# A change to a kernel

A Trainium2 kernel in Tile for eight cores. Each change is traced through the code before it is run; then its result is given, and at the end why.

## The inputs

From the reference program:

~~~python
D_MODEL = 2048
BATCH = 1
SEQ = 256
DEPTH = 1
CHUNK = 64
D_MIX = D_MODEL
N_GROUPS = 4
GROUP_W = D_MIX // N_GROUPS
HEAD_DIM = 64
A_HEADS = GROUP_W // HEAD_DIM
A_HEAD_DIM = HEAD_DIM
A_LORA_W = 64
A_LORA_A = 64
A_LORA_G = 128
A_GN_EPS = A_HEAD_DIM * 1e-5
B_HEADS = GROUP_W // HEAD_DIM
B_HEAD_DIM = HEAD_DIM
IDX_HEADS = 4
IDX_DIM = 64
TOPK_MAX = 256
Q_BLOCK = 128
C_HEADS = GROUP_W // HEAD_DIM
C_HEAD_DIM = HEAD_DIM
LEFT_CHUNKS = 8
REL_CLIP = 256
D_HEADS = GROUP_W // HEAD_DIM
D_KEY_DIM = HEAD_DIM // 2
D_VAL_DIM = HEAD_DIM
RET_GN_EPS = 1e-5
D_FF = 256 * ((8 * D_MODEL // 3 + 255) // 256)
CONV_W = 3
LN_EPS = 1e-5
DEEPNORM_ALPHA = (2 * DEPTH) ** 0.25
DEEPNORM_BETA = (8 * DEPTH) ** -0.25
A_SPLITS = (GROUP_W, GROUP_W, GROUP_W, A_LORA_W, A_LORA_A, A_LORA_G)
B_SPLITS = (GROUP_W, B_HEAD_DIM, B_HEAD_DIM, IDX_HEADS * IDX_DIM, IDX_DIM, IDX_HEADS)
C_SPLITS = (GROUP_W, GROUP_W, GROUP_W)
A_COLS = sum(A_SPLITS)
B_COLS = sum(B_SPLITS)
def setup_float32(seed: int = 0) -> dict:
    key = jax.random.key(0)
    ks = iter(jax.random.split(key, 32))
    nrm = lambda shape, scale: jax.random.normal(next(ks), shape, F32) * scale
    L = DEPTH
    return {
        'x': nrm((BATCH, SEQ, D_MODEL), 1.0),
        'c': nrm((BATCH, D_MODEL), 1.0),
        'w_mod': nrm((L, D_MODEL, 6 * D_MODEL), 0.2 * D_MODEL ** -0.5),
        'b_mod': nrm((L, 6 * D_MODEL), 0.01),
        'w_in': nrm((L, D_MODEL, N_IN), D_MODEL ** -0.5),
        'rwkv_mu': jax.random.uniform(next(ks), (L, A_COLS), F32),
        'rwkv_w0': jax.random.uniform(next(ks), (L, GROUP_W), F32, -6.0, 1.0),
        'rwkv_w2': nrm((L, A_LORA_W, GROUP_W), 0.1 * A_LORA_W ** -0.5),
        'rwkv_a0': nrm((L, GROUP_W), 0.1),
        'rwkv_a2': nrm((L, A_LORA_A, GROUP_W), 0.1 * A_LORA_A ** -0.5),
        'rwkv_g2': nrm((L, A_LORA_G, GROUP_W), A_LORA_G ** -0.5),
        'rwkv_kk': 0.85 + nrm((L, GROUP_W), 0.05),
        'rwkv_ka': 1.0 + nrm((L, GROUP_W), 0.05),
        'rwkv_rk': nrm((L, A_HEADS, A_HEAD_DIM), 0.1),
        'rwkv_ln_g': 1.0 + nrm((L, GROUP_W), 0.02),
        'rwkv_ln_b': nrm((L, GROUP_W), 0.02),
        'chunk_rel_bias': nrm((L, C_HEADS, 2 * REL_CLIP + 1), 0.1),
        'w_out': nrm((L, D_MIX, D_MODEL), DEEPNORM_BETA * D_MIX ** -0.5),
        'ln1_g': 1.0 + nrm((L, D_MODEL), 0.02),
        'ln1_b': nrm((L, D_MODEL), 0.02),
        'w_up': nrm((L, D_MODEL, 2 * D_FF), D_MODEL ** -0.5),
        'conv_w': nrm((L, CONV_W, D_FF), CONV_W ** -0.5),
        'conv_b': nrm((L, D_FF), 0.02),
        'w_down': nrm((L, D_FF, D_MODEL), DEEPNORM_BETA * D_FF ** -0.5),
        'ln2_g': 1.0 + nrm((L, D_MODEL), 0.02),
        'ln2_b': nrm((L, D_MODEL), 0.02),
    }
def setup_float32(seed=0):
    import zlib
    import numpy as np
    out = dict(_drawn_inputs(seed))
    spreads = {}
    factors = {'b_mod': 3.5,
     'rwkv_w2': 8.0,
     'rwkv_a0': 8.0,
     'rwkv_a2': 8.0,
     'rwkv_kk': 8.0,
     'rwkv_ka': 7.767,
     'rwkv_ln_g': 25.128,
     'rwkv_ln_b': 26.469,
     'chunk_rel_bias': 41.836,
     'ln1_g': 2.714,
     'ln1_b': 2.771,
     'conv_b': 8.0,
     'ln2_g': 22.997,
     'ln2_b': 22.07}
    for name, (base, spread) in spreads.items():
        noise = np.random.default_rng([zlib.crc32(name.encode()), seed]).standard_normal(out[name].shape)
        drawn = base * np.exp(spread * noise) if base else spread * noise
        out[name] = jnp.asarray(drawn.astype(out[name].dtype))
    for name, factor in factors.items():
        out[name] = (out[name] * factor).astype(out[name].dtype)
    return out
def setup_inputs():
    return {k: jnp.asarray(v).astype(jnp.bfloat16) for k, v in setup_float32(0).items()}
~~~

## The kernel

This version passes the check below. Parts that the changes do not touch are left out, as marked.

~~~python
from contextlib import ExitStack
import ml_dtypes
import numpy as np
import concourse.bass as bass
from concourse import mybir
BF = mybir.dt.bfloat16
F32 = mybir.dt.float32
ALU = mybir.AluOpType
AF = mybir.ActivationFunctionType
AX = mybir.AxisListType
GROUPS = [list(range(8))]
AXES = ("core_a", "core_b", "hbm")
ALPHA = 2.0 ** 0.25
NEG = -1e30
DSC = -0.5 * float(np.exp(-0.5))
def input_shard_spec():
    return {
        "w_down": (None, AXES, None),
        "conv_w": (None, None, AXES),
        "conv_b": (None, AXES),
        "rwkv_w0": (None, AXES),
        "rwkv_a0": (None, AXES),
# ... lines 23 to 32 left out
def _consts():
    bf = ml_dtypes.bfloat16
    i = np.arange(128)
    ident = np.eye(128)
    anti = ident[::-1]
    blk = (i[:, None] // 64 == i[None, :] // 64).astype(float)
    cm = np.concatenate([np.eye(64) - 1.0 / 64] * 2, axis=0)
    s, t = i[:, None], i[None, :]
    strict = (t > s).astype(float)
    incl = (t >= s).astype(float)
    lev = []
    for l in range(7):
        b = 1 << l
        lev.append(((s // (2 * b) == t // (2 * b)) & ((s // b) % 2 == 0) & ((t // b) % 2 == 1)).astype(float))
    cbf = np.concatenate([ident, anti, blk, blk / 64.0, cm, strict, incl, strict, incl, lev[0].T] + lev, axis=1).astype(bf)
    p = np.arange(128)
    sel = np.zeros((128, 128))
    sel[(p // 16) % 4, p] = 1.0
    bm = 0.25 * ((p[:, None] // 64 == p[None, :] // 64) & (p[:, None] % 16 == p[None, :] % 16))
    q = np.arange(128)
    k0 = np.arange(128)
    k1 = np.arange(256)
    cmask = np.zeros((128, 384))
    cmask[:, 0:128] = np.where(k0[None] < ((q[:, None] // 64) + 1) * 64, 0.0, NEG)
    cmask[:, 128:] = np.where(k1[None] < (((q[:, None] + 128) // 64) + 1) * 64, 0.0, NEG)
    cf = np.concatenate([sel, bm, ident, cmask], axis=1).astype(np.float32)
    pc = np.zeros((8, 128, 640))
    for h in range(8):
        lg = np.log1p(-(2.0 ** (-5.0 - h)))
        d = np.arange(256)[None, :] - i[:, None]
        pc[h, :, :256] = np.where(d >= 0, np.exp(lg * np.maximum(d, 0)), 0.0) * 32 ** -0.5
        sl = 2.0 ** (-(h + 1.0))
        pc[h, :, 256:384] = cmask[:, :128] - sl * np.abs(q[:, None] - k0[None])
        pc[h, :, 384:] = cmask[:, 128:] - sl * np.abs(q[:, None] + 128 - k1[None])
    return cbf, cf, pc.reshape(8 * 128, 640).astype(np.float32)
def kernel(tc, ins, outs):
    with ExitStack() as st:
        st.enter_context(tc.manual_schedule())
        _body(tc, ins, outs[0], st)
def _body(tc, ins, out, st):
    nc = tc.nc
    P = st.enter_context(tc.sbuf_pool(name="main", bufs=1))
    W2 = st.enter_context(tc.sbuf_pool(name="wm", bufs=2))
    PF = st.enter_context(tc.psum_pool(name="pf", bufs=5))
    PA = st.enter_context(tc.psum_pool(name="pa", bufs=3))
    cnt = [0]
    cur = [P]
    def psf():
        cnt[0] += 1
        return PF.tile([128, 512], F32, tag="pf", name=f"pf{cnt[0]}")
    def psa():
        cnt[0] += 1
        return PA.tile([128, 512], F32, tag="pa", name=f"pa{cnt[0]}")
    def sb(shape, dt=BF, name=None, pool=None, tag=None):
        cnt[0] += 1
        kw = {"tag": tag} if tag else {}
        return (P if tag and pool is None else pool or cur[0]).tile(list(shape), dt, name=name or f"t{cnt[0]}", **kw)
    V, A, PO, S = nc.vector, nc.scalar, nc.gpsimd, nc.sync
    def mm(out_, l, r, start=True, stop=True):
        nc.tensor.matmul(out_, l, r, start=start, stop=stop, skip_group_check=True)
    def flat(ap, n=2):
        return ap.rearrange("p a b -> p (a b)") if n == 2 else ap.rearrange("p a b c -> p (a b c)")
    cbf_np, cf_np, pc_np = _consts()
    cbf_d = nc.inline_tensor(cbf_np, name="cbf")
    cf_d = nc.inline_tensor(cf_np, name="cf")
    pc_d = nc.inline_tensor(pc_np, name="pcc")
    pid = nc.sync.partition_id()
    pidg = nc.gpsimd.partition_id()
    idt = sb([128, 128], BF, "idt")
    ident = idt[:]
    c16 = sb([16, 128], BF, "c16")
    A.dma_start(out=c16[:], in_=ins["c"][0].rearrange("(k p) -> k p", p=128))
    A.dma_start(out=idt[:], in_=cbf_d[:, 0:128])
    bm_row = sb([1, 6, 256], BF, "bm_row")
    wmv = ins["w_mod"][0].rearrange("(k p) n -> p k n", p=128)
    xs = sb([128, 2, 2048], BF, "xs", tag="t8a")
    wm = [sb([128, 16, 256], BF, f"wm{v}", W2, "wm") for v in range(2)]
    def wmload(t_, v):
        S.dma_start(out=t_[:], in_=wmv[:, :, bass.ds(pid * 256 + 2048 * v, 256)])
    wmload(wm[0], 0)
    wmload(wm[1], 1)
    for t in range(2):
        S.dma_start(out=xs[:, t], in_=ins["x"][0, t * 128 : (t + 1) * 128, :])
    wiv = ins["w_in"][0].rearrange("(k p) n -> p k n", p=128)
    wsh = sb([128, 16, 89], BF, "wsh")
    wi = sb([128, 16, 640], BF, "wi", tag="wid")
    S.dma_start(out=wsh[:, :, 0:32], in_=wiv[:, :, bass.ds(pid * 32 + 1536, 32)])
    S.dma_start(out=wsh[:, :, 32:89], in_=wiv[:, :, bass.ds(pid * 57 + 2304, 57)])
    def segload(dst, base, w):
        S.dma_start(out=wi[:, :, dst : dst + w], in_=wiv[:, :, bass.ds(pid * w + base, w)])
    rows = sb([11, 128], BF, "rows")
    V.memset(rows[:], 0.0)
    PO.dma_start(out=bm_row[:], in_=ins["b_mod"].rearrange("o (v r) -> o v r", v=6)[:, :, bass.ds(pidg * 256, 256)])
    srcs = [ins[n][:, :] for n in ("rwkv_w0", "rwkv_a0", "rwkv_kk", "rwkv_ka")] + [ins["rwkv_rk"][0], ins["rwkv_ln_g"][:, :], ins["rwkv_ln_b"][:, :]]
    for j, s_ in enumerate(srcs):
        PO.dma_start(out=rows[j : j + 1, :].rearrange("o (s n) -> o s n", s=2),
                     in_=bass.AP(tensor=s_.tensor, offset=s_.offset, ap=[[64, 1], [0, 2], [1, 64]]))
    cbf = sb([128, cbf_np.shape[1]], BF, "cbf_s")
    anti = cbf[:, 128:256]
    blk1 = cbf[:, 256:384]
    blk64 = cbf[:, 384:512]
    cm = cbf[:, 512:576]
    trimask = cbf[:, 576:1088]
    lev0t = cbf[:, 1088:1216]
    lev = cbf[:, 1216:2112].rearrange("p (l t) -> p l t", l=7)
    cf = sb([128, 768], F32, "cf_s")
    pcs = sb([128, 640], F32, "pcs")
    sel, bmat, identf, cmask = cf[:, 0:128], cf[:, 128:256], cf[:, 256:384], cf[:, 384:768]
    dmask, alibi = pcs[:, 0:256], pcs[:, 256:640]
    wa2 = sb([128, 64], BF, "wa2")
    g2 = sb([128, 64], BF, "g2")
    hank = sb([128, 256], BF, "hank")
    muv = ins["rwkv_mu"][0, 0:1536].rearrange("(s n) -> s n", s=3)
    segload(0, 0, 64)
    S.dma_start(out=rows[7:8, :].rearrange("o (s n) -> o s n", s=2), in_=muv[0:2, bass.ds(pid * 64, 64)].unsqueeze(0))
    segload(64, 512, 64)
    S.dma_start(out=rows[8:9, 0:64], in_=muv[2:3, bass.ds(pid * 64, 64)])
    segload(128, 1024, 64)
    S.dma_start(out=rows[9:11, :], in_=ins["rwkv_mu"][0, 1536:1792].rearrange("(j c) -> j c", j=2))
    S.dma_start(out=wa2[0:64, :], in_=ins["rwkv_w2"][0])
    segload(192, 5316, 64)
    S.dma_start(out=wa2[64:128, :], in_=ins["rwkv_a2"][0])
    S.dma_start(out=cbf[:, 128:2112], in_=cbf_d[:, 128:2112])
    S.dma_start(out=g2[:], in_=ins["rwkv_g2"][0])
    segload(320, 1792, 64)
    segload(256, 4292, 32)
    segload(288, 4548, 32)
    rb0 = ins["chunk_rel_bias"][0, 0, 129:130]
    S.dma_start(out=hank[:], in_=bass.AP(tensor=rb0.tensor, offset=rb0.offset, ap=[[1, 128], [1, 256]]))
    S.dma_start(out=cf[:], in_=cf_d[:, :])
    S.dma_start(out=pcs[:], in_=pc_d[bass.ds(pid * 128, 128), :])
    segload(384, 2756, 64)
    segload(448, 3268, 64)
    segload(512, 3780, 64)
    segload(576, 4804, 64)
    wo = sb([128, 2, 2048], BF, "wo")
    for m in range(4):
        S.dma_start(out=wo[(m % 2) * 64 : (m % 2) * 64 + 64, m // 2, :], in_=ins["w_out"][0, bass.ds(pid * 64 + 512 * m, 64), :])
    wmx = {v: sb([128, 16, 256], BF, f"wmx{v}", W2, "wm") for v in (2, 3, 4, 5)}
    wmload(wmx[2], 2)
    wmload(wmx[3], 3)
    lnc = sb([32, 128], BF, "lnc")
    for j, n in enumerate(["ln1_g", "ln1_b"]):
        S.dma_start(out=lnc[16 * j : 16 * j + 16, :], in_=ins[n][0].rearrange("(k p) -> k p", p=128))
    cvr = sb([24, 128], BF, "cvr")
    V.memset(cvr[:], 0.0)
    S.dma_start(out=cvr[0:15, :], in_=ins["conv_w"][0, :, 0:640].rearrange("j (t c) -> j t c", c=128))
    S.dma_start(out=cvr[15:18, 0:64], in_=ins["conv_w"][0, :, 640:704])
    S.dma_start(out=cvr[18:23, :], in_=ins["conv_b"][0, 0:640].rearrange("(t c) -> t c", c=128))
    S.dma_start(out=cvr[23:24, 0:64], in_=ins["conv_b"][0:1, 640:704])
    xres = sb([128, 512], BF, "xres")
    for t in range(2):
        S.dma_start(out=xres[t * 64 : t * 64 + 64, :], in_=ins["x"][0, bass.ds(pid * 16 + t * 128, 16), :].rearrange("a (g c) -> g a c", g=4))
    lnr = sb([4, 4, 512], BF, "lnr")
    for j, n in enumerate(["ln1_g", "ln1_b", "ln2_g", "ln2_b"]):
        S.dma_start(out=lnr[:, j], in_=ins[n][0].rearrange("(g c) -> g c", g=4))
    wmload(wmx[4], 4)
    wmload(wmx[5], 5)
    wuv = ins["w_up"][0].rearrange("(k p) n -> p k n", p=128)
    wu = sb([128, 16, 1408], BF, "wu")
    for lo, hi in [(0, 256), (256, 512), (512, 704)]:
        for u in range(2):
            S.dma_start(out=wu[:, :, u * 704 + lo : u * 704 + hi], in_=wuv[:, :, bass.ds(pid * 704 + u * 5632 + lo, hi - lo)])
    wd = sb([128, 6, 2048], BF, "wd", tag="wid")
    S.dma_start(out=wd[:, 0:2, :], in_=ins["w_down"][0, 0:256, :].rearrange("(j p) n -> p j n", p=128))
    S.dma_start(out=wd[:, 2:5, :], in_=ins["w_down"][0, 256:640, :].rearrange("(j p) n -> p j n", p=128))
    S.dma_start(out=wd[0:64, 5, :], in_=ins["w_down"][0, 640:704, :])
    def bcast(pairs, **kw):
        with tc.collective(replica_groups=GROUPS, shared_outs=[a for _, _, a in pairs], sems=len(pairs)) as c:
            incs = [c.remote_dma_broadcast_einops(o_, i_, remote_sem=c.sems[n], **kw) for n, (o_, i_, _) in enumerate(pairs)]
            for n, (_, _, a) in enumerate(pairs):
                c.wait_inc(c.sems[n], incs[n], acquire=[a])
    th16 = sb([16, 128], F32)
    A.activation(th16[:], c16[:], AF.Tanh, scale=0.5)
    ch16 = sb([16, 128], F32)
    V.tensor_scalar(ch16[:], c16[:], 0.5, None, ALU.mult)
    cs16 = sb([16, 128], BF)
    V.scalar_tensor_tensor(cs16[:], th16[:], 1.0, ch16[:], ALU.add, ALU.mult)
    pc_ = psf()
    mm(pc_[:, 0:16], cs16[:], ident[0:16, 0:16])
    cT = sb([128, 16], BF, "cT")
    V.tensor_copy(cT[:], pc_[:, 0:16])
    one1 = sb([1, 1], BF)
    V.memset(one1[:], 1.0)
    halfm = sb([128, 1], F32, "halfm")
    V.memset(halfm[:], -0.5)
    def mod_cols(tiles, vs, nm):
        nv = len(vs)
        pm = psf()
        first = True
        for vi in range(nv):
            for j in range(2):
                col = vi * 2 + j
                for k in range(16):
                    mm(pm[:, col : col + 1], tiles[vi][:, k, j * 128 : (j + 1) * 128], cT[:, k : k + 1], start=first, stop=False)
                    first = False
                mm(pm[:, col : col + 1], bm_row[:, vs[vi], j * 128 : (j + 1) * 128], one1[:], start=False, stop=True)
        sr = sb([128, 2 * nv], F32, nm + "s", pool=P)
        V.tensor_copy(sr[:], pm[:, 0 : 2 * nv])
        dst = sb([128, 8, 2 * nv], F32, nm + "d", pool=P)
        bcast([(dst[:], sr[:], dst[:])], repeat="R p c -> S p R c")
        return dst
    md1 = mod_cols(wm, (0, 1), "md1")
    xT = sb([128, 16, 256], BF, "xT", tag="t8b")
    hT = sb([128, 16, 256], BF, "hT", tag="t8c")
    for kk in range(8):
        px = psf()
        for j in range(2):
            k = kk * 2 + j
            for t in range(2):
                mm(px[:, j * 256 + t * 128 : j * 256 + t * 128 + 128], xs[:, t, k * 128 : (k + 1) * 128], ident, start=(j == 0 and t == 0))
        dst = flat(xT[:, 2 * kk : 2 * kk + 2, :])
        if kk % 2:
            A.copy(dst, px[:])
        else:
            V.tensor_copy(dst, px[:])
    sc1p = sb([128, 16], F32)
    V.tensor_scalar(sc1p[:].rearrange("p (r j) -> p r j", j=2), md1[:, :, 2:4], 1.0, None, ALU.add)
    sh1 = sb([128, 16], F32)
    V.tensor_copy(sh1[:].rearrange("p (r j) -> p r j", j=2), md1[:, :, 0:2])
    for k in range(16):
        if k % 3 == 2:
            A.activation(hT[:, k], xT[:, k], AF.Identity, bias=sh1[:, k : k + 1], scale=sc1p[:, k : k + 1])
        else:
            V.tensor_scalar(hT[:, k], xT[:, k], sc1p[:, k : k + 1], sh1[:, k : k + 1], ALU.mult, ALU.add)
    shb = sb([128, 2, 89], BF, "shb")
    for t in range(2):
        pq = psf()
        for k in range(16):
            mm(pq[:, 0:89], hT[:, k, t * 128 : (t + 1) * 128], wsh[:, k, :], start=(k == 0))
        V.tensor_copy(shb[:, t], pq[:, 0:89])
    lor = sb([128, 2, 256], BF, "lor")
# ... lines 265 to 270 left out
    cv = sb([128, 24], F32, "cv")
    lnT = sb([128, 32], F32, "lnT")
    cur[0] = mxs.enter_context(tc.sbuf_pool(name="mx", bufs=1))
    RX = mxs.enter_context(tc.sbuf_pool(name="rx", bufs=2))
    def proj(i, pp, off=0):
        for k in range(16):
            mm(pp[:, off : off + 256], wi[:, k, i * 128 : (i + 1) * 128], hT[:, k], start=(k == 0), stop=(k == 15))
    epsc = sb([128, 3], F32, "epsc")
    V.memset(epsc[:, 0:1], 65536.0 * 64e-5)
# ... lines 280 to 287 left out
    hv = sb([128, 4], F32, "hv")
    def rsq(x_, n, nm, bias=None):
        ln_ = sb([n, x_.shape[1]], F32, nm + "l", pool=cur[0], tag=f"rsql{x_.shape[1]}")
        if bias is None:
            A.activation(ln_[:], x_, AF.Ln, scale=65536.0)
        else:
            A.activation(ln_[:], x_, AF.Ln, bias=bias, scale=65536.0)
        rs = sb([n, x_.shape[1]], F32, nm, pool=cur[0], tag=f"rsqo{x_.shape[1]}")
        A.activation(rs[:], ln_[:], AF.Exp, bias=epsc[0:n, 2:3], scale=-0.5)
        return rs
    gD2 = {}
    def genA():
# ... lines 300 to 312 left out
        def shiftmix(pp, lo, n, mucol, outs_, nm):
            tmp = sb([128, 256], BF, nm + "_t")
            A.activation(tmp[lo : lo + n], pp[lo : lo + n, 1:257], AF.Identity, scale=omu[lo : lo + n, mucol : mucol + 1])
            return tmp
        def shift2(pp, lo, n, mucol, tmp, dst, c):
            if c is None:
                V.scalar_tensor_tensor(dst, pp[lo : lo + n, 0:256], vc[lo : lo + n, mucol : mucol + 1], tmp[lo : lo + n], ALU.mult, ALU.add)
            else:
                V.scalar_tensor_tensor(dst, pp[lo : lo + n, c * 128 : c * 128 + 128], vc[lo : lo + n, mucol : mucol + 1], tmp[lo : lo + n, c * 128 : c * 128 + 128], ALU.mult, ALU.add)
# ... lines 322 to 394 left out
        AR = sb([128, 2, 128], BF, "AR")
        KB = sb([128, 2, 128], BF, "KB")
# ... lines 397 to 414 left out
        TM = sb([128, 2, 4, 128], BF, "TM")
# ... lines 416 to 421 left out
        XX = [None, None]
        NL = sb([128, 2, 6, 128], BF, "NL")
# ... lines 424 to 444 left out
        for l in range(1, 7):
# ... lines 446 to 449 left out
            IZ = [sb([128, 128], BF, f"IZ{c}_{l}", pool=RX, tag=f"IZ{c}") for c in range(2)]
# ... lines 451 to 472 left out
            XX = nX
# ... lines 474 to 505 left out
        py = psa()
# ... lines 507 to 523 left out
    def softmax_pv(pS, biases, vtok, ydst, nm):
        pt = sb([128, 384], BF, nm + "pt")
        for qt in range(2):
            nk = 128 * (qt + 1)
            sm = sb([128, nk], F32, f"{nm}sm{qt}")
            mx = sb([128, 1], F32, f"{nm}mx{qt}")
            V.tensor_tensor_reduce(sm[:], pS[qt], biases[qt], 1.0, -3e38, ALU.add, ALU.max, mx[:])
            nm_ = sb([128, 1], F32, f"{nm}nm{qt}")
            V.tensor_scalar(nm_[:], mx[:], -1.0, None, ALU.mult)
            yield
            pe = sb([128, nk], BF, f"{nm}pe{qt}")
            su = sb([128, 1], F32, f"{nm}su{qt}")
            A.activation(pe[:], sm[:], AF.Exp, bias=nm_[:], accum_out=su[:])
            yield
            rs = sb([128, 1], F32, f"{nm}rs{qt}")
            V.reciprocal(rs[:], su[:])
            pb_ = sb([128, nk], BF, f"{nm}pb{qt}")
            V.tensor_scalar(pb_[:], pe[:], rs[:], None, ALU.mult)
            yield
            pt_ps = psf()
            for kt in range(qt + 1):
                mm(pt_ps[:, kt * 128 : kt * 128 + 128], pb_[:, kt * 128 : kt * 128 + 128], ident, start=(kt == 0))
            A.copy(pt[:, 128 * qt : 128 * qt + nk], pt_ps[:, 0:nk])
            yield
        po_ = psf()
        lo = 64 if nm == "B" else 0
        mm(po_[lo : lo + 64, 0:256], vtok[0], pt[:, 0:256], start=True, stop=False)
        mm(po_[lo : lo + 64, 128:256], vtok[1], pt[:, 256:384], start=False)
        A.copy(ydst, po_[lo : lo + 64, 0:256])
        yield
    qB = sb([64, 256], BF, "qB")
    def genD1():
        p4 = psf()
        proj(2, p4)
        qD = sb([32, 256], BF, "qD")
        kD = sb([32, 256], BF, "kD")
        A.copy(qD[:], p4[0:32, 0:256])
        A.copy(kD[:], p4[32:64, 0:256])
        A.mul(qB[:], p4[64:128, 0:256], 0.125)
        yield
        pd = psf()
        mm(pd[:, 0:256], kD[:, 0:128], qD[:], start=True)
        mm(pd[:, 256:384], kD[:, 128:256], qD[:, 128:256], start=False)
        sDT = sb([128, 384], BF, "sDT")
        V.tensor_tensor(sDT[:, 0:256], pd[:, 0:256], dmask, ALU.mult)
        V.tensor_tensor(sDT[:, 256:384], pd[:, 256:384], dmask[:, 0:128], ALU.mult)
        gD2["sDT"] = sDT
        yield
    def genC():
        p2 = psf()
        proj(3, p2)
        qC = sb([64, 256], BF, "qC")
        kC = sb([64, 256], BF, "kC")
        A.mul(qC[:], p2[0:64, 0:256], 0.125)
        A.copy(kC[:], p2[64:128, 0:256])
        yield
        pSC = []
        for qt in range(2):
            nk = 128 * (qt + 1)
            pS_ = psf()
            mm(pS_[:, 0:nk], qC[:, qt * 128 : (qt + 1) * 128], kC[:, 0:nk], start=True, stop=False)
            for kt in range(qt + 1):
                o = 128 * (qt - kt)
                mm(pS_[:, kt * 128 : (kt + 1) * 128], hank[:, o : o + 128], anti, start=False, stop=(kt == qt))
            pSC.append(pS_[:, 0:nk])
        yield
        p3 = psf()
        proj(4, p3)
        vCD = sb([128, 256], BF, "vCD")
        A.copy(vCD[:], p3[:, 0:256])
        yield
        pvc = psf()
        for t in range(2):
            mm(pvc[:, t * 64 : t * 64 + 64], vCD[0:64, t * 128 : (t + 1) * 128], ident[0:64, 0:64], start=(t == 0))
        vX = sb([128, 4, 64], BF, "vX")
        A.copy(flat(vX[:, 0:2]), pvc[:, 0:128])
        pvc = psf()
        for t in range(2):
            mm(pvc[:, t * 64 : 64 + t * 64], vCD[64:128, t * 128 : (t + 1) * 128], cm[64:128, :], start=(t == 0))
        A.copy(flat(vX[:, 2:4]), pvc[:, 0:128])
        gD2["v"] = vX
        yield
        yield from softmax_pv(pSC, [cmask[:, 0:128], cmask[:, 128:384]], [vX[:, 0], vX[:, 1]], yCD[0:64, :], "C")
    def genD2():
        vX, sDT, sD = gD2["v"], gD2["sDT"], gD2["s"]
        pyd = psf()
        mm(pyd[0:64, 0:256], vX[:, 2], sDT[:, 0:256], start=True, stop=False)
        mm(pyd[0:64, 128:256], vX[:, 3], sDT[:, 256:384], start=False)
        sq = sb([64, 256], BF, "sqD")
        A.activation(sq[:], pyd[0:64, 0:256], AF.Square)
        yield
        pv_ = psf()
        mm(pv_[0:64, 0:256], blk64[0:64, 0:64], sq[:])
        rs = rsq(pv_[0:64, 0:256], 64, "rsD", bias=epsc[0:64, 1:2])
        yield
        yn = sb([64, 256], F32, "ynD")
        V.tensor_tensor(yn[:], pyd[0:64, 0:256], rs[:], ALU.mult)
        V.tensor_tensor(yCD[64:128, :], yn[:], sD[:], ALU.mult)
        yield
    def genB():
# ... lines 624 to 631 left out
        for t in range(2):
            mm(pki[0:64, 256 + t * 128 : 384 + t * 128], shB[:, t, 0:64], ident, start=False)
        qiT = sb([128, 2, 256], BF, "qiT")
        kiT = sb([128, 256], BF, "kiT")
        kB = sb([64, 256], BF, "kB")
        V.tensor_copy(flat(qiT[:]), pqi[:])
        A.copy(kiT[:], pki[:, 0:256])
        A.copy(kB[:], pki[0:64, 256:512])
        wif = sb([128, 2, 4], F32, "wif")
        V.tensor_copy(wif[:], shB[:, :, 448:452])
        yield
        accs = []
        for qt in range(2):
            nk = 128 * (qt + 1)
            rl = sb([128, 4, nk], F32, f"rl{qt}", pool=cur[0], tag="rl")
            off = 0 if qt == 0 else 128
            acc = sb([128, nk], F32, f"acc{qt}")
            for b0 in range(2):
                pL = psf()
                for hp in range(2):
                    mm(pL[:, hp * nk : hp * nk + nk], qiT[b0 * 64 : b0 * 64 + 64, hp, qt * 128 : (qt + 1) * 128], kiT[b0 * 64 : b0 * 64 + 64, 0:nk], start=(hp == 0))
                A.activation(rl[:, b0::2], pL[:, 0 : 2 * nk].rearrange("p (h n) -> p h n", h=2), AF.Relu)
                yield
            for h in range(4):
                V.scalar_tensor_tensor(acc[:], rl[:, h], wif[:, qt, h : h + 1], cmask[:, off : off + nk] if h == 0 else acc[:], ALU.mult, ALU.add)
                yield
            accs.append(acc)
        sal = []
        for qt in range(2):
            nk = 128 * (qt + 1)
            off = 0 if qt == 0 else 128
            acc = accs[qt]
            lo = 64 if qt == 0 else 0
            wk = sb([128, nk], F32, f"wk{qt}")
            m8 = sb([128, 8], F32, f"m8{qt}")
            sa = sb([128, nk], F32, f"sa{qt}")
            if qt == 0:
                PO.memset(sa[0:64, :], 0.0)
            src = acc
            for rnd in range(8):
                V.max(m8[lo:128, :], src[lo:128, :])
                yield
                V.match_replace(wk[lo:128, :], m8[lo:128, :], src[lo:128, :], -2e30)
                src = wk
                yield
            V.tensor_scalar(sa[lo:128, :], wk[lo:128, :], -1.5e30, NEG, ALU.is_ge, ALU.mult)
            PO.tensor_tensor(sa[:], sa[:], alibi[:, off : off + nk], ALU.add)
            sal.append(sa[:])
            yield
        pSB = []
        for qt in range(2):
            nk = 128 * (qt + 1)
            pS_ = psf()
            mm(pS_[:, 0:nk], qB[:, qt * 128 : (qt + 1) * 128], kB[:, 0:nk])
            pSB.append(pS_[:, 0:nk])
        yield
        yield from softmax_pv(pSB, sal, [shB[:, 0, 64:128], shB[:, 1, 64:128]], yAB[64:128, :], "B")
    md = {}
    def genM():
        md["gt1"] = mod_cols([wmx[2]], (2,), "gt1")
        yield
    def genV():
        pcv = psf()
        mm(pcv[:, 0:24], cvr[:], ident[0:24, 0:24], start=True)
        mm(pcv[:, 24:56], lnc[:], ident[0:32, 0:32], start=False)
        V.tensor_copy(cv[:], pcv[:, 0:24])
        V.tensor_copy(lnT[:], pcv[:, 24:56])
        yield
    a, b = genA(), genB()
    def c_chain():
        yield from genD1()
        yield from genC()
        yield from genD2()
        yield from genM()
        yield from genV()
    c = c_chain()
    done = object()
    def adv(g, n=1):
        for _ in range(n):
            if next(g, done) is done:
                return False
        return True
    adv(a, 2)
    adv(b, 1)
# ... lines 716 to 720 left out
    adv(c, 1)
    alive = [True, True, True]
    while any(alive):
        if alive[0]:
# ... lines 725 to 731 left out
    L2 = st.enter_context(tc.sbuf_pool(name="late2", bufs=2, reuse_waits="tile"))
    def gt_tile(mdt, nm):
        lt = sb([128, 4, 2, 4, 16], F32, nm + "lt", pool=cur[0], tag="gtlt")
        for jj in range(4):
            src = mdt[:, jj // 2 :: 2, jj % 2]
            V.tensor_scalar(lt[:, jj], src.unsqueeze(1).unsqueeze(3).broadcast_to((128, 2, 4, 16)), 1.0, None, ALU.add)
        pg = psf()
        for jj in range(4):
            mm(pg[:, jj * 128 : (jj + 1) * 128], lt[:, jj].rearrange("p t g a -> p (t g a)"), identf, start=(jj == 0))
        g_ = sb([128, 512], F32, nm)
        A.copy(g_[:], pg[:])
        return g_
    GT1 = gt_tile(md["gt1"], "GT1")
    xa = sb([128, 512], F32, "xa")
    V.tensor_scalar(xa[:], xres[:], ALPHA, None, ALU.mult)
    def scatter_sum(compute, nm, between=None):
        rcv = sb([128, 8, 512], BF, nm + "rcv", tag="t8b" if nm == "o" else "t8c")
        snd = sb([128, 8, 512], BF, nm + "snd", tag="t8a")
        with tc.collective(replica_groups=GROUPS, shared_outs=[rcv[:]], sems=2) as c:
            inc = []
            for t in range(2):
                for g in range(4):
                    pp = compute(t, g)
                    if g % 2:
                        A.copy(snd[:, t * 4 + g], pp[:])
                    else:
                        V.tensor_copy(snd[:, t * 4 + g], pp[:])
                inc.append(c.remote_dma_broadcast_einops(rcv[64 * t : 64 * t + 64], snd[:, 4 * t : 4 * t + 4], remote_sem=c.sems[t],
                                                         rearrange="R (S a) g c -> S (g a) R c", sizes=dict(a=16)))
            for t in range(2):
                c.wait_inc(c.sems[t], inc[t], acquire=[rcv[64 * t : 64 * t + 64]])
        if between:
            between()
        pz_ = psa()
        for r in range(8):
            mm(pz_[:], ident, rcv[:, r], start=(r == 0), stop=(r == 7))
        return pz_
    def wout(t, g):
        pp = psf()
        mm(pp[:], yCD[:, t * 128 : (t + 1) * 128], wo[:, 1, g * 512 : (g + 1) * 512], start=True, stop=False)
        mm(pp[:], yAB[:, t * 128 : (t + 1) * 128], wo[:, 0, g * 512 : (g + 1) * 512], start=False)
        return pp
    def lnorm(pz_, gt_, res, nm):
        z = sb([128, 512], F32, nm + "z")
        V.tensor_tensor(z[:], pz_[:], gt_[:], ALU.mult)
        V.tensor_tensor(z[:], z[:], res[:], ALU.add)
        st_ = sb([128, 6], F32, nm + "st")
        V.bn_stats(st_[:], z[:])
        mv = sb([128, 2], F32, nm + "mv")
        V.bn_aggr(mv[:], st_[:])
        V.scalar_tensor_tensor(mv[:, 1:2], mv[:, 0:1], mv[:, 0:1], mv[:, 1:2], ALU.mult, ALU.add)
        pm_ = psa()
        mm(pm_[:, 0:2], bmat, mv[:])
        ms = sb([128, 2], F32, nm + "ms")
        V.tensor_copy(ms[:], pm_[:, 0:2])
        nv = sb([128, 1], F32, nm + "nv")
        V.scalar_tensor_tensor(nv[:], ms[:, 0:1], ms[:, 0:1], ms[:, 1:2], ALU.mult, ALU.subtract)
        V.tensor_scalar(nv[:], nv[:], -1.0, 1e-5, ALU.mult, ALU.add)
        rstd = sb([128, 1], F32, nm + "rstd")
        PO.tensor_tensor(rstd[:], nv[:], halfm[:, 0:1], ALU.pow)
        return z, ms, rstd
    def between():
        md["ss"] = mod_cols([wmx[3], wmx[4]], (3, 4), "ss")
    LNB = []
    def ln_rows():
        selb = sb([4, 128], BF, "selb")
        V.tensor_copy(selb[:], sel[0:4, :])
        for j in range(4):
            pb2 = psf()
            mm(pb2[:], selb[:], lnr[:, j])
            l_ = sb([128, 512], F32, f"LNB{j}")
            A.copy(l_[:], pb2[:])
            LNB.append(l_)
    pz1 = scatter_sum(wout, "o", between)
    z1, ms1, rs1 = lnorm(pz1, GT1, xa, "l1")
    zb = sb([128, 512], BF, "zb")
    V.tensor_scalar(zb[:], z1[:], ms1[:, 0:1], rs1[:], ALU.subtract, ALU.mult)
    ptz = psa()
    for j in range(4):
        mm(ptz[:, j * 128 : (j + 1) * 128], zb[:, j * 128 : (j + 1) * 128], ident, start=(j == 0))
    zs = sb([128, 4, 4, 2, 16], BF, "zs")
    pv4 = ptz[:].rearrange("p (j t g a) -> p j t g a", j=4, t=2, g=4)
    V.tensor_copy(zs[:, :, :, 0, :].rearrange("p g j a -> p j g a"), pv4[:, :, 0])
    A.copy(zs[:, :, :, 1, :].rearrange("p g j a -> p j g a"), pv4[:, :, 1])
    zT = sb([128, 8, 16, 2, 16], BF, "zT", tag="t8a")
    bcast([(zT[:].rearrange("p r k t a -> p r (k t a)"), zs[:].rearrange("p g j t a -> p (g j t a)"), zT[:].rearrange("p r k t a -> p r (k t a)"))], repeat="R p c -> S p R c")
    md2 = md["ss"]
    sc2p = sb([128, 16], F32, "sc2p")
    G2c = sb([128, 16], F32, "G2c")
    B2c = sb([128, 16], F32, "B2c")
    r2 = lambda ap: ap.rearrange("p (r j) -> p r j", j=2)
    V.tensor_scalar(r2(sc2p[:]), md2[:, :, 2:4], 1.0, None, ALU.add)
    V.tensor_tensor(G2c[:], sc2p[:], lnT[:, 0:16], ALU.mult)
    V.tensor_tensor(B2c[:], sc2p[:], lnT[:, 16:32], ALU.mult)
    V.tensor_tensor(r2(B2c[:]), r2(B2c[:]), md2[:, :, 0:2], ALU.add)
    ln_rows()
    gt2d = mod_cols([wmx[5]], (5,), "gt2")
    zn = sb([128, 512], F32, "zn")
    x1a = sb([128, 512], F32, "x1a")
    h2 = sb([128, 16, 256], BF, "h2", tag="t8b")
    for k in range(16):
        for t in range(2):
            V.tensor_scalar(h2[:, k, t * 128 : (t + 1) * 128].rearrange("p (r a) -> p r a", r=8), zT[:, :, k, t], G2c[:, k : k + 1], B2c[:, k : k + 1], ALU.mult, ALU.add)
    f = sb([128, 6, 256], BF, "f")
    tap = lambda j, m: 5 * j + m if m < 5 else 15 + j
    for m in range(6):
        n = 128 if m < 5 else 64
        pg_ = psf()
        pu_ = psf()
        for k in range(16):
            mm(pg_[0:n, 0:256], wu[:, k, m * 128 : m * 128 + n], h2[:, k], start=(k == 0), stop=(k == 15))
# ... lines 843 to 845 left out
        V.memset(gp[:, 0:2], 0.0)
        A.copy(gp[0:n, 2:258], pg_[0:n, 0:256])
        cvt = sb([128, 256], F32, f"cvt{m}", pool=L2, tag="cvt")
        V.tensor_scalar(cvt[0:n], gp[0:n, 2:258], cv[0:n, tap(2, m) : tap(2, m) + 1], cv[0:n, 18 + m : 19 + m], ALU.mult, ALU.add)
        V.scalar_tensor_tensor(cvt[0:n], gp[0:n, 1:257], cv[0:n, tap(1, m) : tap(1, m) + 1], cvt[0:n], ALU.mult, ALU.add)
        V.scalar_tensor_tensor(cvt[0:n], gp[0:n, 0:256], cv[0:n, tap(0, m) : tap(0, m) + 1], cvt[0:n], ALU.mult, ALU.add)
        sg = sb([128, 256], F32, f"sg{m}", pool=L2, tag="sg")
        A.activation(sg[0:n], cvt[0:n], AF.Silu)
        V.tensor_tensor(f[0:n, m], pu_[0:n, 0:256], sg[0:n], ALU.mult)
        if m == 0:
            GT2 = gt_tile(gt2d, "GT2")
            V.tensor_scalar(zn[:], z1[:], ms1[:, 0:1], rs1[:], ALU.subtract, ALU.mult)
            PO.tensor_tensor(zn[:], zn[:], LNB[0][:], ALU.mult)
            PO.tensor_tensor(zn[:], zn[:], LNB[1][:], ALU.add)
            PO.tensor_scalar(x1a[:], zn[:], ALPHA, None, ALU.mult)
    def wdown(t, g):
        pp = psf()
        for m in range(6):
            n = 128 if m < 5 else 64
            mm(pp[:], f[0:n, m, t * 128 : (t + 1) * 128], wd[0:n, m, g * 512 : (g + 1) * 512], start=(m == 0), stop=(m == 5))
        return pp
    pz2_ = scatter_sum(wdown, "d")
    z2, ms2, rs2 = lnorm(pz2_, GT2, x1a, "l2")
    V.tensor_scalar(z2[:], z2[:], ms2[:, 0:1], rs2[:], ALU.subtract, ALU.mult)
    V.tensor_tensor(z2[:], z2[:], LNB[2][:], ALU.mult)
    ob = sb([128, 512], BF, "ob")
    V.tensor_tensor(ob[:], z2[:], LNB[3][:], ALU.add)
    og = sb([128, 8, 512], BF, "og", tag="t8b")
    bcast([(og[:], ob[:], og[:])], repeat="R p c -> S p R c")
    for t in range(2):
        for g in range(4):
            e = nc.sync if g % 2 else nc.scalar
            e.dma_start(out=out[0, t * 128 : (t + 1) * 128, g * 512 : (g + 1) * 512].rearrange("(r a) c -> a r c", r=8),
                        in_=og[t * 64 + g * 16 : t * 64 + g * 16 + 16, :, :])
~~~

## The check

Each version is built for the chip and then run in the instruction-level simulator with its race detector on. The run must end, and the outputs must be finite and agree with the reference within bounds. A version can fail by a data race, a semaphore race, a deadlock, NaN or inf, wrong values, a read of memory that it has not written, or a refusal by the build. The simulator fills memory that was never written with NaN and refuses most reads of bytes that still belong to an earlier tile. Tile gives a tile its slot at its first write; tiles of one tag take their slots in the order in which the code first writes them, while other ready work may be reordered; a deadlock over slots is found when the kernel is built.

## Change 1, to the kernel above

~~~diff
--- before.py
+++ after.py
@@ -55,16 +55,17 @@
     cmask = np.zeros((128, 384))
     cmask[:, 0:128] = np.where(k0[None] < ((q[:, None] // 64) + 1) * 64, 0.0, NEG)
     cmask[:, 128:] = np.where(k1[None] < (((q[:, None] + 128) // 64) + 1) * 64, 0.0, NEG)
-    cf = np.concatenate([sel, bm, ident, cmask], axis=1).astype(np.float32)
-    pc = np.zeros((8, 128, 640))
+    cbf = np.concatenate([cbf, sel.astype(bf), bm.astype(bf), cmask.astype(bf)], axis=1)
+    pc = np.zeros((8, 128, 256))
+    al = np.zeros((8, 128, 384))
     for h in range(8):
         lg = np.log1p(-(2.0 ** (-5.0 - h)))
         d = np.arange(256)[None, :] - i[:, None]
         pc[h, :, :256] = np.where(d >= 0, np.exp(lg * np.maximum(d, 0)), 0.0) * 32 ** -0.5
         sl = 2.0 ** (-(h + 1.0))
-        pc[h, :, 256:384] = cmask[:, :128] - sl * np.abs(q[:, None] - k0[None])
-        pc[h, :, 384:] = cmask[:, 128:] - sl * np.abs(q[:, None] + 128 - k1[None])
-    return cbf, cf, pc.reshape(8 * 128, 640).astype(np.float32)
+        al[h, :, :128] = cmask[:, :128] - sl * np.abs(q[:, None] - k0[None])
+        al[h, :, 128:] = cmask[:, 128:] - sl * np.abs(q[:, None] + 128 - k1[None])
+    return cbf, al.reshape(8 * 128, 384).astype(bf), pc.reshape(8 * 128, 256).astype(np.float32)
 def kernel(tc, ins, outs):
     with ExitStack() as st:
         st.enter_context(tc.manual_schedule())
@@ -92,9 +93,9 @@
         nc.tensor.matmul(out_, l, r, start=start, stop=stop, skip_group_check=True)
     def flat(ap, n=2):
         return ap.rearrange("p a b -> p (a b)") if n == 2 else ap.rearrange("p a b c -> p (a b c)")
-    cbf_np, cf_np, pc_np = _consts()
+    cbf_np, al_np, pc_np = _consts()
     cbf_d = nc.inline_tensor(cbf_np, name="cbf")
-    cf_d = nc.inline_tensor(cf_np, name="cf")
+    al_d = nc.inline_tensor(al_np, name="alb")
     pc_d = nc.inline_tensor(pc_np, name="pcc")
     pid = nc.sync.partition_id()
     pidg = nc.gpsimd.partition_id()
@@ -113,13 +114,21 @@
     wmload(wm[1], 1)
     for t in range(2):
         S.dma_start(out=xs[:, t], in_=ins["x"][0, t * 128 : (t + 1) * 128, :])
+    ring = []
+    def after(inst, other, sync=True):
+        tc.add_manual_dep(inst.ins, other.ins.name,
+                          mybir.DependencyInfo(mybir.DependencyClass.Sync if sync else mybir.DependencyClass.NoSync, mybir.DependencyReason.DATA), reason="order")
+    def thr(inst, depth=3):
+        if len(ring) >= depth:
+            after(inst, ring[-depth])
+        ring.append(inst)
     wiv = ins["w_in"][0].rearrange("(k p) n -> p k n", p=128)
     wsh = sb([128, 16, 89], BF, "wsh")
     wi = sb([128, 16, 640], BF, "wi", tag="wid")
-    S.dma_start(out=wsh[:, :, 0:32], in_=wiv[:, :, bass.ds(pid * 32 + 1536, 32)])
+    first_wsh = S.dma_start(out=wsh[:, :, 0:32], in_=wiv[:, :, bass.ds(pid * 32 + 1536, 32)])
     S.dma_start(out=wsh[:, :, 32:89], in_=wiv[:, :, bass.ds(pid * 57 + 2304, 57)])
     def segload(dst, base, w):
-        S.dma_start(out=wi[:, :, dst : dst + w], in_=wiv[:, :, bass.ds(pid * w + base, w)])
+        return S.dma_start(out=wi[:, :, dst : dst + w], in_=wiv[:, :, bass.ds(pid * w + base, w)])
     rows = sb([11, 128], BF, "rows")
     V.memset(rows[:], 0.0)
     PO.dma_start(out=bm_row[:], in_=ins["b_mod"].rearrange("o (v r) -> o v r", v=6)[:, :, bass.ds(pidg * 256, 256)])
@@ -135,42 +144,41 @@
     trimask = cbf[:, 576:1088]
     lev0t = cbf[:, 1088:1216]
     lev = cbf[:, 1216:2112].rearrange("p (l t) -> p l t", l=7)
-    cf = sb([128, 768], F32, "cf_s")
-    pcs = sb([128, 640], F32, "pcs")
-    sel, bmat, identf, cmask = cf[:, 0:128], cf[:, 128:256], cf[:, 256:384], cf[:, 384:768]
-    dmask, alibi = pcs[:, 0:256], pcs[:, 256:640]
+    sel = cbf[0:4, 2112:2240]
+    cmask = cbf[:, 2368:2752]
+    dmask = sb([128, 256], F32, "dmask")
+    alibi = sb([128, 384], BF, "alibi")
+    identf = sb([128, 128], F32, "identf")
+    bmat = sb([128, 128], F32, "bmat")
     wa2 = sb([128, 64], BF, "wa2")
     g2 = sb([128, 64], BF, "g2")
     hank = sb([128, 256], BF, "hank")
     muv = ins["rwkv_mu"][0, 0:1536].rearrange("(s n) -> s n", s=3)
-    segload(0, 0, 64)
-    S.dma_start(out=rows[7:8, :].rearrange("o (s n) -> o s n", s=2), in_=muv[0:2, bass.ds(pid * 64, 64)].unsqueeze(0))
-    segload(64, 512, 64)
-    S.dma_start(out=rows[8:9, 0:64], in_=muv[2:3, bass.ds(pid * 64, 64)])
-    segload(128, 1024, 64)
-    S.dma_start(out=rows[9:11, :], in_=ins["rwkv_mu"][0, 1536:1792].rearrange("(j c) -> j c", j=2))
-    S.dma_start(out=wa2[0:64, :], in_=ins["rwkv_w2"][0])
-    segload(192, 5316, 64)
-    S.dma_start(out=wa2[64:128, :], in_=ins["rwkv_a2"][0])
-    S.dma_start(out=cbf[:, 128:2112], in_=cbf_d[:, 128:2112])
-    S.dma_start(out=g2[:], in_=ins["rwkv_g2"][0])
+    muq = [(0, 0), (64, 512), (128, 1024)]
+    for i_, (d_, b_) in enumerate(muq):
+        thr(segload(d_, b_, 64))
+    thr(S.dma_start(out=rows[7:8, :].rearrange("o (s n) -> o s n", s=2), in_=muv[0:2, bass.ds(pid * 64, 64)].unsqueeze(0)))
+    thr(S.dma_start(out=rows[8:9, 0:64], in_=muv[2:3, bass.ds(pid * 64, 64)]))
+    thr(S.dma_start(out=rows[9:11, :], in_=ins["rwkv_mu"][0, 1536:1792].rearrange("(j c) -> j c", j=2)))
+    thr(segload(192, 5316, 64))
+    thr(S.dma_start(out=wa2[0:64, :], in_=ins["rwkv_w2"][0]))
+    thr(S.dma_start(out=wa2[64:128, :], in_=ins["rwkv_a2"][0]))
+    thr(S.dma_start(out=cbf[:, 128:], in_=cbf_d[:, 128:]))
+    thr(S.dma_start(out=g2[:], in_=ins["rwkv_g2"][0]))
     segload(320, 1792, 64)
     segload(256, 4292, 32)
     segload(288, 4548, 32)
+    S.dma_start(out=dmask[:], in_=pc_d[bass.ds(pid * 128, 128), :])
+    segload(384, 2756, 64)
+    segload(448, 3268, 64)
     rb0 = ins["chunk_rel_bias"][0, 0, 129:130]
     S.dma_start(out=hank[:], in_=bass.AP(tensor=rb0.tensor, offset=rb0.offset, ap=[[1, 128], [1, 256]]))
-    S.dma_start(out=cf[:], in_=cf_d[:, :])
-    S.dma_start(out=pcs[:], in_=pc_d[bass.ds(pid * 128, 128), :])
-    segload(384, 2756, 64)
-    segload(448, 3268, 64)
     segload(512, 3780, 64)
     segload(576, 4804, 64)
+    S.dma_start(out=alibi[:], in_=al_d[bass.ds(pid * 128, 128), :])
     wo = sb([128, 2, 2048], BF, "wo")
     for m in range(4):
         S.dma_start(out=wo[(m % 2) * 64 : (m % 2) * 64 + 64, m // 2, :], in_=ins["w_out"][0, bass.ds(pid * 64 + 512 * m, 64), :])
-    wmx = {v: sb([128, 16, 256], BF, f"wmx{v}", W2, "wm") for v in (2, 3, 4, 5)}
-    wmload(wmx[2], 2)
-    wmload(wmx[3], 3)
     lnc = sb([32, 128], BF, "lnc")
     for j, n in enumerate(["ln1_g", "ln1_b"]):
         S.dma_start(out=lnc[16 * j : 16 * j + 16, :], in_=ins[n][0].rearrange("(k p) -> k p", p=128))
@@ -186,8 +194,11 @@
     lnr = sb([4, 4, 512], BF, "lnr")
     for j, n in enumerate(["ln1_g", "ln1_b", "ln2_g", "ln2_b"]):
         S.dma_start(out=lnr[:, j], in_=ins[n][0].rearrange("(g c) -> g c", g=4))
-    wmload(wmx[4], 4)
-    wmload(wmx[5], 5)
+    wmx = {v: sb([128, 16, 256], BF, f"wmx{v}", W2, "wm") for v in (2, 3)}
+    wmx[5] = sb([128, 16, 256], BF, "wmx5", tag="t8b")
+    wmx[4] = sb([128, 16, 256], BF, "wmx4", tag="t8a")
+    for v in (2, 3, 5, 4):
+        wmload(wmx[v], v)
     wuv = ins["w_up"][0].rearrange("(k p) n -> p k n", p=128)
     wu = sb([128, 16, 1408], BF, "wu")
     for lo, hi in [(0, 256), (256, 512), (512, 704)]:
@@ -216,6 +227,7 @@
     V.memset(one1[:], 1.0)
     halfm = sb([128, 1], F32, "halfm")
     V.memset(halfm[:], -0.5)
+    last = {}
     def mod_cols(tiles, vs, nm):
         nv = len(vs)
         pm = psf()
@@ -228,33 +240,31 @@
                     first = False
                 mm(pm[:, col : col + 1], bm_row[:, vs[vi], j * 128 : (j + 1) * 128], one1[:], start=False, stop=True)
         sr = sb([128, 2 * nv], F32, nm + "s", pool=P)
-        V.tensor_copy(sr[:], pm[:, 0 : 2 * nv])
+        last["sr"] = V.tensor_copy(sr[:], pm[:, 0 : 2 * nv])
         dst = sb([128, 8, 2 * nv], F32, nm + "d", pool=P)
         bcast([(dst[:], sr[:], dst[:])], repeat="R p c -> S p R c")
         return dst
     md1 = mod_cols(wm, (0, 1), "md1")
-    xT = sb([128, 16, 256], BF, "xT", tag="t8b")
+    after(first_wsh, last["sr"])
     hT = sb([128, 16, 256], BF, "hT", tag="t8c")
+    pxs = []
     for kk in range(8):
-        px = psf()
+        px = psf() if kk < 5 else psa()
         for j in range(2):
             k = kk * 2 + j
             for t in range(2):
                 mm(px[:, j * 256 + t * 128 : j * 256 + t * 128 + 128], xs[:, t, k * 128 : (k + 1) * 128], ident, start=(j == 0 and t == 0))
-        dst = flat(xT[:, 2 * kk : 2 * kk + 2, :])
-        if kk % 2:
-            A.copy(dst, px[:])
-        else:
-            V.tensor_copy(dst, px[:])
+        pxs.append(px)
     sc1p = sb([128, 16], F32)
     V.tensor_scalar(sc1p[:].rearrange("p (r j) -> p r j", j=2), md1[:, :, 2:4], 1.0, None, ALU.add)
     sh1 = sb([128, 16], F32)
     V.tensor_copy(sh1[:].rearrange("p (r j) -> p r j", j=2), md1[:, :, 0:2])
     for k in range(16):
-        if k % 3 == 2:
-            A.activation(hT[:, k], xT[:, k], AF.Identity, bias=sh1[:, k : k + 1], scale=sc1p[:, k : k + 1])
+        src = pxs[k // 2][:, (k % 2) * 256 : (k % 2) * 256 + 256]
+        if k % 4 >= 2:
+            A.activation(hT[:, k], src, AF.Identity, bias=sh1[:, k : k + 1], scale=sc1p[:, k : k + 1])
         else:
-            V.tensor_scalar(hT[:, k], xT[:, k], sc1p[:, k : k + 1], sh1[:, k : k + 1], ALU.mult, ALU.add)
+            V.tensor_scalar(hT[:, k], src, sc1p[:, k : k + 1], sh1[:, k : k + 1], ALU.mult, ALU.add)
     shb = sb([128, 2, 89], BF, "shb")
     for t in range(2):
         pq = psf()
@@ -653,7 +663,7 @@
                 A.activation(rl[:, b0::2], pL[:, 0 : 2 * nk].rearrange("p (h n) -> p h n", h=2), AF.Relu)
                 yield
             for h in range(4):
-                V.scalar_tensor_tensor(acc[:], rl[:, h], wif[:, qt, h : h + 1], cmask[:, off : off + nk] if h == 0 else acc[:], ALU.mult, ALU.add)
+                PO.scalar_tensor_tensor(acc[:], rl[:, h], wif[:, qt, h : h + 1], cmask[:, off : off + nk] if h == 0 else acc[:], ALU.mult, ALU.add)
                 yield
             accs.append(acc)
         sal = []
@@ -664,7 +674,7 @@
             lo = 64 if qt == 0 else 0
             wk = sb([128, nk], F32, f"wk{qt}")
             m8 = sb([128, 8], F32, f"m8{qt}")
-            sa = sb([128, nk], F32, f"sa{qt}")
+            sa = sb([128, nk], BF, f"sa{qt}")
             if qt == 0:
                 PO.memset(sa[0:64, :], 0.0)
             src = acc
@@ -688,7 +698,8 @@
         yield from softmax_pv(pSB, sal, [shB[:, 0, 64:128], shB[:, 1, 64:128]], yAB[64:128, :], "B")
     md = {}
     def genM():
-        md["gt1"] = mod_cols([wmx[2]], (2,), "gt1")
+        d_ = mod_cols([wmx[v] for v in (2, 3, 5, 4)], (2, 3, 5, 4), "mdx")
+        md["gt1"], md["sh2"], md["gt2"], md["sc2"] = (d_[:, :, 2 * i : 2 * i + 2] for i in range(4))
         yield
     def genV():
         pcv = psf()
@@ -702,8 +713,10 @@
         yield from genD1()
         yield from genC()
         yield from genD2()
+        PO.tensor_copy(identf[:], ident)
+        PO.tensor_copy(bmat[:], cbf[:, 2240:2368])
+        yield from genV()
         yield from genM()
-        yield from genV()
     c = c_chain()
     done = object()
     def adv(g, n=1):
@@ -741,7 +754,6 @@
         g_ = sb([128, 512], F32, nm)
         A.copy(g_[:], pg[:])
         return g_
-    GT1 = gt_tile(md["gt1"], "GT1")
     xa = sb([128, 512], F32, "xa")
     V.tensor_scalar(xa[:], xres[:], ALPHA, None, ALU.mult)
     def scatter_sum(compute, nm, between=None):
@@ -790,12 +802,23 @@
         rstd = sb([128, 1], F32, nm + "rstd")
         PO.tensor_tensor(rstd[:], nv[:], halfm[:, 0:1], ALU.pow)
         return z, ms, rstd
+    LNB = []
+    sc2p = sb([128, 16], F32, "sc2p")
+    G2c = sb([128, 16], F32, "G2c")
+    B2c = sb([128, 16], F32, "B2c")
+    GT = {}
     def between():
-        md["ss"] = mod_cols([wmx[3], wmx[4]], (3, 4), "ss")
-    LNB = []
+        GT[1] = gt_tile(md["gt1"], "GT1")
+        ln_rows()
+        GT[2] = gt_tile(md["gt2"], "GT2")
+        r2 = lambda ap: ap.rearrange("p (r j) -> p r j", j=2)
+        V.tensor_scalar(r2(sc2p[:]), md["sc2"], 1.0, None, ALU.add)
+        V.tensor_tensor(G2c[:], sc2p[:], lnT[:, 0:16], ALU.mult)
+        V.tensor_tensor(B2c[:], sc2p[:], lnT[:, 16:32], ALU.mult)
+        V.tensor_tensor(r2(B2c[:]), r2(B2c[:]), md["sh2"], ALU.add)
     def ln_rows():
         selb = sb([4, 128], BF, "selb")
-        V.tensor_copy(selb[:], sel[0:4, :])
+        V.tensor_copy(selb[:], sel)
         for j in range(4):
             pb2 = psf()
             mm(pb2[:], selb[:], lnr[:, j])
@@ -803,7 +826,7 @@
             A.copy(l_[:], pb2[:])
             LNB.append(l_)
     pz1 = scatter_sum(wout, "o", between)
-    z1, ms1, rs1 = lnorm(pz1, GT1, xa, "l1")
+    z1, ms1, rs1 = lnorm(pz1, GT[1], xa, "l1")
     zb = sb([128, 512], BF, "zb")
     V.tensor_scalar(zb[:], z1[:], ms1[:, 0:1], rs1[:], ALU.subtract, ALU.mult)
     ptz = psa()
@@ -815,17 +838,6 @@
     A.copy(zs[:, :, :, 1, :].rearrange("p g j a -> p j g a"), pv4[:, :, 1])
     zT = sb([128, 8, 16, 2, 16], BF, "zT", tag="t8a")
     bcast([(zT[:].rearrange("p r k t a -> p r (k t a)"), zs[:].rearrange("p g j t a -> p (g j t a)"), zT[:].rearrange("p r k t a -> p r (k t a)"))], repeat="R p c -> S p R c")
-    md2 = md["ss"]
-    sc2p = sb([128, 16], F32, "sc2p")
-    G2c = sb([128, 16], F32, "G2c")
-    B2c = sb([128, 16], F32, "B2c")
-    r2 = lambda ap: ap.rearrange("p (r j) -> p r j", j=2)
-    V.tensor_scalar(r2(sc2p[:]), md2[:, :, 2:4], 1.0, None, ALU.add)
-    V.tensor_tensor(G2c[:], sc2p[:], lnT[:, 0:16], ALU.mult)
-    V.tensor_tensor(B2c[:], sc2p[:], lnT[:, 16:32], ALU.mult)
-    V.tensor_tensor(r2(B2c[:]), r2(B2c[:]), md2[:, :, 0:2], ALU.add)
-    ln_rows()
-    gt2d = mod_cols([wmx[5]], (5,), "gt2")
     zn = sb([128, 512], F32, "zn")
     x1a = sb([128, 512], F32, "x1a")
     h2 = sb([128, 16, 256], BF, "h2", tag="t8b")
@@ -853,7 +865,6 @@
         A.activation(sg[0:n], cvt[0:n], AF.Silu)
         V.tensor_tensor(f[0:n, m], pu_[0:n, 0:256], sg[0:n], ALU.mult)
         if m == 0:
-            GT2 = gt_tile(gt2d, "GT2")
             V.tensor_scalar(zn[:], z1[:], ms1[:, 0:1], rs1[:], ALU.subtract, ALU.mult)
             PO.tensor_tensor(zn[:], zn[:], LNB[0][:], ALU.mult)
             PO.tensor_tensor(zn[:], zn[:], LNB[1][:], ALU.add)
@@ -865,7 +876,7 @@
             mm(pp[:], f[0:n, m, t * 128 : (t + 1) * 128], wd[0:n, m, g * 512 : (g + 1) * 512], start=(m == 0), stop=(m == 5))
         return pp
     pz2_ = scatter_sum(wdown, "d")
-    z2, ms2, rs2 = lnorm(pz2_, GT2, x1a, "l2")
+    z2, ms2, rs2 = lnorm(pz2_, GT[2], x1a, "l2")
     V.tensor_scalar(z2[:], z2[:], ms2[:, 0:1], rs2[:], ALU.subtract, ALU.mult)
     V.tensor_tensor(z2[:], z2[:], LNB[2][:], ALU.mult)
     ob = sb([128, 512], BF, "ob")
~~~

### Trace

1. Hunks in diff order.
   - `_consts` widens `cbf` with `sel`, `bm` and `cmask` in bf16, and splits the alibi table off as a bf16 array. `cf` goes.
   - `after`, `thr` and `ring` add manual dependencies. `first_wsh` is kept and `segload` now returns its instruction.
   - `dmask`, `alibi`, `identf` and `bmat` become tiles; `sel` and `cmask` become slices of `cbf`. Sync DMAs are reordered.
   - `wmx[5]` goes to tag `t8b` and `wmx[4]` to `t8a`; `wmx[2]` and `wmx[3]` stay in `wm`.
   - `xT` goes: eight PSUM tiles (five `pf`, three `pa`) feed `hT` directly.
   - The index accumulation moves to GpSimd; `sa` becomes bf16.
   - One `mod_cols` call covers 2, 3, 5 and 4. GpSimd copies fill `identf` and `bmat`; `genV` precedes `genM`.
   - `between` now builds GT1, the LN rows, GT2 and `sc2p`/`G2c`/`B2c`.

2. Column arithmetic of `cbf`. The old widths are 128+128+128+128+64 = 576, then four masks to 1088, `lev[0].T` to 1216 and seven levels to 2112. The additions end at 2240, 2368 and 2752. `sel = cbf[0:4, 2112:2240]`, `bmat` from `cbf[:, 2240:2368]` and `cmask = cbf[:, 2368:2752]` match. The tile is `cbf_np.shape[1]` wide and `cbf[:, 128:]` is loaded whole, so each new slice has a writer.

3. Does bf16 spoil the values? `sel` holds 0 and 1; `bm` holds 0 and 0.25. Alibi is a power of two times an integer of at most 255, which needs eight significant bits, just what bf16 carries, so unmasked entries are exact. A masked entry stays near -1e30. `sa` is 0 or about -1e30 before the add, so 0 plus alibi is exact and the rest stays hugely negative yet finite (about -1e30 or -2e30). The threshold -1.5e30 still separates a masked -1e30 from a replaced -2e30. No value fault here.

4. `after(first_wsh, last["sr"])` makes an early sync DMA wait for a vector copy traced later. Does a cycle form? `sr` needs `pm`. `pm` needs `wm[0]` and `wm[1]` (sync DMAs ahead of `first_wsh`), `bm_row` (GpSimd DMA), `cT` (from `c16` and `idt`, scalar DMAs) and `one1`. Earlier vector work is two memsets, `ch16`, `cs16`, `cT`, `one1` and `halfm`; none reads a sync DMA behind `first_wsh`. PE work before it is `pc_` and `pm`. So the sync queue halts, `sr` completes and the queue moves on. Whether the builder takes an edge towards a later-traced instruction is not shown by the printed lines; the graph is acyclic.

5. `thr`: the fourth call waits on the first, the fifth on the second, and so on to the eleventh on the eighth. Each target is earlier on the same sync queue. `after` puts the dependent instruction first and the awaited one second in `add_manual_dep`, the same direction in both uses. These edges only delay.

6. Tag order. `t8a`: `xs`, `wmx4`, `osnd`, `zT`, `dsnd`. `t8b`: `wmx5`, `orcv`, `h2`, `og`. Each is 8192 bytes per partition: 16×256×2 for `wmx`, 2×2048×2 for `xs`. `wmload(wmx[4], 4)` waits for the `xs` readers, the px matmuls, whose inputs are `xs` and `ident`, loaded ahead of it. `wmx2` and `wmx3` wait for the `md1` matmuls, which `sr` already implies. The following `wu` and `wd` loads wait behind; `wd` needs `wi` released by the projections, which read only `wi` and `hT`. No cycle among them.

7. Could a peer write `orcv` over a live `wmx5`? Its PE readers are in `genM`, traced before `scatter_sum`. `shared_outs=[rcv[:]]` declares the slot to the collective and the tile is ordered after `wmx5` in that tag. `zT` after `osnd` is as printed before.

8. PSUM for px. `pf` has five slots: `pc_` takes one, `pm` the next, px0 to px2 the other three, px3 reuses `pc_`'s and px4 `pm`'s after `sr`. px5 to px7 take the three `pa` slots. So all eight are held until `hT` reads them. `hT` needs `md1`, whose matmuls precede px on PE and need no further slot. Then `pq` waits for px0's release. Trips: k=0,1 read px0 on vector; k=2,3 read px1 on scalar; k=14,15 read px7 on scalar. Each bank has one reader engine, and vector and scalar sit on different banks, which the Trainium skill's PSUM page requires of two engines running at once. Both engines may read fp32 PSUM with SBUF scalars. The columns `(k % 2) * 256` match the writes at `j * 256`.

9. GpSimd operands. The moved `scalar_tensor_tensor` reads `rl`, `wif` and `cmask` or `acc`, all SBUF; `rl` is already evacuated by scalar. The rule against GpSimd touching PSUM is kept. Successive `acc` updates stay on the same partitions, so each core rereads its own output, and the semaphores into `V.max` are Tile's. The skill does not list this opcode for GpSimd, a remaining doubt. `identf` and `bmat` copies are SBUF to SBUF. The softmax pair is PSUM plus bf16 SBUF, one PSUM input.

10. Modulation order. `vs` is (2, 3, 5, 4) and the tiles come in the same order. Columns 0:2 are gt1 (2), 2:4 sh2 (3), 4:6 gt2 (5) and 6:8 sc2 (4). The old code took sh2 from v=3 and sc2 from v=4: equal. `pm[:, 0:8]` holds all; `dst` is [128, 8, 8], and each slice is [128, 8, 2], indexed by `gt_tile` as before. `bm_row[:, vs[vi]]` follows the value, not the position.

11. First readers. `identf` is read in `gt_tile`, inside `between`, after `c_chain` wrote it; `bmat` in `lnorm`, later. `lnT` is written in `genV`, ahead of `between`. `ln_rows` is defined before `scatter_sum` calls `between`. `LNB`, `GT`, `G2c` and `B2c` all exist by then, and `zn` reads `LNB[0]` later still. Left-out lines could name `identf` or `cmask`; nothing printed suggests an early use.

12. In `between`, six `psf` tiles are taken in turn, each evacuated at once by scalar, so five slots suffice. `gtlt` is rewritten only after GT1's matmuls. No collective is opened there any longer, and the removed `bcast` calls took their own waits along. Space: `cbf` grows 1280 bytes and four tiles add 2816, while 5632 leave.

13. Weighing. No fault emerged. The riskiest access is the `wmx[4]` load into the slot of `xs`, closed by the release after the px matmuls, whose inputs are all loaded ahead of it. Lesser doubts are the edge to a later-traced instruction and GpSimd's `scalar_tensor_tensor`. The forecast is that the version passes.

Verdict before the run: it passes the check (chance of passing: 82 in 100).

### Result

The version was refused by the build.

~~~text
ValueError: I-551: Engine Pool is invalid for TensorScalarPtr instruction. Must be DVE. A scalar_tensor_tensor runs only on the Vector engine (DVE), and the compiler refuses the program. Use nc.vector.scalar_tensor_tensor
~~~

## Trying a fix

Step 9 left this opcode on GpSimd as a remaining doubt. The message's "Engine Pool" is `PO`, and its TensorScalarPtr instruction is the `scalar_tensor_tensor` in `genB` with the pointer scalar `wif[:, qt, h : h + 1]`. The change turned `V` into `PO` on that line, which is traced eight times, for two `qt` and four `h`; every other printed `scalar_tensor_tensor` is on `V`. The repair has to give this opcode the only engine that may run it, the Vector engine. Splitting it into a multiply and an add on GpSimd would need a per-partition scalar or a broadcast operand there, plus another tile or rewrite, so the one name is changed back. The bf16 `cmask` stays an SBUF input. The other printed `PO` calls are copies, memsets, `tensor_tensor` and an immediate `tensor_scalar`.

~~~diff
--- before.py
+++ after.py
@@ -664,5 +664,5 @@
                 yield
             for h in range(4):
-                PO.scalar_tensor_tensor(acc[:], rl[:, h], wif[:, qt, h : h + 1], cmask[:, off : off + nk] if h == 0 else acc[:], ALU.mult, ALU.add)
+                V.scalar_tensor_tensor(acc[:], rl[:, h], wif[:, qt, h : h + 1], cmask[:, off : off + nk] if h == 0 else acc[:], ALU.mult, ALU.add)
                 yield
             accs.append(acc)
~~~

The line is again the engine choice that the first version built with, and only the dtype of `cmask` differs, so the refusal should go. No tile, slot or byte is added. The refusal came before any run, so a second fault may be hidden: above all the edge from `first_wsh` to the later-traced `sr` copy, and the new users of `t8a` and `t8b`. Both look acyclic in the printed code, so passing is more likely than not. Chance of passing: 77 in 100.

The patched version passed the check.

The run confirms that the one changed name cures the fault, and that the new edges and slots pass the check; it was not run on a chip. The patch gives up only the move of the index accumulation to GpSimd. The list of the other printed `PO` calls given before the run is incomplete: `PO.dma_start(out=bm_row[:], ...)` and the `rows` loads are DMAs. The code shows no other place to mend.

## Why change 1 failed

A `scalar_tensor_tensor` may run only on the Vector engine, even where every operand lies in SBUF. The rule comes from the build's message. Before the change the same call was on `V`, which kept it legal. No order of events, shape or memory enters.

On a chip. The build refuses this version, so no program exists and nothing reaches a chip.

The trace in hindsight. Step 9 held the deciding line and misjudged it. It tested memory ("all SBUF"), the order of the cores and the semaphores, then called the opcode on GpSimd "a remaining doubt" and moved on. Step 13 ranked that doubt as lesser and named the `wmx[4]` load as the riskiest access. Operands reachable by an engine were taken as showing that the engine accepts the opcode.

The printed code gave a hint rather than proof: the `PO` compute calls printed before the change are `memset`, `tensor_tensor` and `tensor_scalar`, so the moved call was the only one of its kind on Pool.

The other doubt of step 13, the edge to a later-traced instruction, did no harm: the patched version keeps it and passes.

Step 12's count is right but incomplete: `cbf` grows 640 columns, 1280 bytes; the four tiles add 1024+768+512+512 = 2816; `cf` and `pcs` free 3072+2560 = 5632. These stand, but `sa` also shrinks, which the step omits; the two `mdx` tiles hold as many elements as the six tiles they replace. The conclusion of no overflow is unaffected.

To carry over. When a change moves a compute call to another engine, check that the engine accepts that opcode, apart from whether it can reach the operands; a `scalar_tensor_tensor` must stay on the Vector engine.
